# A change to a kernel

A Trainium2 kernel in raw Bass. Each change is traced through the code before it is run; then its result is given, and at the end why.

## The inputs

From the reference program:

~~~python
D_MODEL = 1024
BATCH = 1
SEQ = 128
DEPTH = 1
DEC_BATCH = 1
DEC_SEQ = 128
PAST_LEN = 128
GRID_W = 64
D_S5 = 768
S5_H = 16
N_S5_GROUPS = D_S5 // S5_H
S5_STATE = 64
D_FNET = D_MODEL - D_S5
N_FNET_GROUPS = 4
FNET_GW = D_FNET // N_FNET_GROUPS
N_EXPERTS = 32
TOP_K = 4
D_FF = D_MODEL
SWIGLU_LIMIT = 7.0
SWIGLU_ALPHA = 1.702
RMS_EPS = 1e-6
DT_MIN = 1e-3
DT_MAX = 1e-1
POS_TEMP = 10000.0
kernel_name = 'hymba_s5_fnet_moe_diffusion_step'
_drawn_inputs = setup_inputs
def setup_inputs(seed: int = 0) -> dict:
    key = jax.random.key(seed)
    ks = jax.random.split(key, 32)
    f32 = jnp.float32
    def nrm(k, shape, scale):
        return scale * jax.random.normal(k, shape, f32)
    G, P, H, E, D = N_S5_GROUPS, S5_STATE, S5_H, N_EXPERTS, D_MODEL
    lam_im = jnp.broadcast_to(jnp.pi * jnp.arange(P, dtype=f32), (DEPTH, 2, G, P)) + nrm(ks[7], (DEPTH, 2, G, P), 0.01)
    return {
        'x_prompt': nrm(ks[0], (BATCH, SEQ, D), 1.0),
        'x_sample': nrm(ks[1], (DEC_BATCH, DEC_SEQ, D), 1.0),
        'c': nrm(ks[2], (DEC_BATCH, D), 1.0),
        'state_s5_re': nrm(ks[3], (DEC_BATCH, DEPTH, 2, G, P), 0.3),
        'state_s5_im': nrm(ks[4], (DEC_BATCH, DEPTH, 2, G, P), 0.3),
        'c_ctx': nrm(ks[5], (D,), 1.0),
        'w_ada': nrm(ks[6], (DEPTH, D, 6 * D), D ** -0.5),
        'b_ada': nrm(ks[8], (DEPTH, 6 * D), 0.01),
        'norm1_g': 1.0 + nrm(ks[9], (DEPTH, D), 0.02),
        'w_in': nrm(ks[10], (DEPTH, D, D), D ** -0.5),
        's5_lam_re': -0.5 + nrm(ks[11], (DEPTH, 2, G, P), 0.01),
        's5_lam_im': lam_im,
        's5_log_dt': jax.random.uniform(ks[12], (DEPTH, 2, G), f32, math.log(DT_MIN), math.log(DT_MAX)),
        's5_b_re': nrm(ks[13], (DEPTH, 2, G, P, H), (2 * H) ** -0.5),
        's5_b_im': nrm(ks[14], (DEPTH, 2, G, P, H), (2 * H) ** -0.5),
        's5_c_re': nrm(ks[15], (DEPTH, 2, G, H, P), (2 * P) ** -0.5),
        's5_c_im': nrm(ks[16], (DEPTH, 2, G, H, P), (2 * P) ** -0.5),
        's5_d': nrm(ks[17], (DEPTH, D_S5), 1.0),
        's5_w_glu': nrm(ks[18], (DEPTH, D_S5, D_S5), D_S5 ** -0.5),
        'w_fnet': nrm(ks[19], (DEPTH, N_FNET_GROUPS, FNET_GW, FNET_GW), FNET_GW ** -0.5),
        'w_out': nrm(ks[20], (DEPTH, D, D), D ** -0.5),
        'norm2_g': 1.0 + nrm(ks[21], (DEPTH, D), 0.02),
        'w_router': nrm(ks[22], (DEPTH, D, E), D ** -0.5),
        'b_router': nrm(ks[23], (DEPTH, E), 0.01),
        'w_gate': nrm(ks[24], (DEPTH, E, D, D_FF), D ** -0.5),
        'b_gate': nrm(ks[25], (DEPTH, E, D_FF), 0.01),
        'w_up': nrm(ks[26], (DEPTH, E, D, D_FF), D ** -0.5),
        'b_up': nrm(ks[27], (DEPTH, E, D_FF), 0.01),
        'w_down': nrm(ks[28], (DEPTH, E, D_FF, D), D_FF ** -0.5),
        'b_down': nrm(ks[29], (DEPTH, E, D), 0.01),
        'norm_f_g': 1.0 + nrm(ks[30], (D,), 0.02),
    }
def setup_inputs(seed=0):
    import zlib
    import numpy as np
    out = dict(_drawn_inputs(seed))
    spreads = {}
    factors = {'s5_lam_re': 3.835,
     'b_router': 3.139,
     'b_gate': 8.0,
     'b_up': 8.0,
     'b_down': 8.0,
     'norm_f_g': 2.764}
    for name, (base, spread) in spreads.items():
        noise = np.random.default_rng([zlib.crc32(name.encode()), seed]).standard_normal(out[name].shape)
        drawn = base * np.exp(spread * noise) if base else spread * noise
        out[name] = __import__('jax').numpy.asarray(drawn.astype(out[name].dtype))
    for name, factor in factors.items():
        out[name] = (out[name] * factor).astype(out[name].dtype)
    return out
~~~

## The kernel

This version passes the check below. Parts that the changes do not touch are left out, as marked.

~~~python
import math
from contextlib import ExitStack
import numpy as np
import concourse.bass as bass
from concourse import mybir
F32 = mybir.dt.float32
BF16 = mybir.dt.bfloat16
I32 = mybir.dt.int32
ALU = mybir.AluOpType
ACT = mybir.ActivationFunctionType
AX = mybir.AxisListType
P = 128
D = 1024
L = 128
KD = D // P
CH = 4
NC = L // CH
# ... lines 18 to 23 left out
TC = 2 * NC
NE = 32
SL_ = 32
NR = NE + 4 * 2 * L // SL_
NRT = NR + 1
HALF = 512
QU = D // 4
MODW = 256
EPS = 1e-6
TWO_PI = 2.0 * math.pi
C1 = 6.28125
C2 = float(np.float32(np.round((TWO_PI - C1) * 2.0 ** 20) / 2.0 ** 20))
# ... lines 36 to 46 left out
def constant_tile(w_fnet):
    t = np.zeros((P, CW), np.float32)
    def put(name, a):
        t[:a.shape[0], _C[name][0]:_C[name][0] + a.shape[1]] = a
    put("ident", np.eye(P))
    put("ones", np.ones((P, P)))
    ssel = np.zeros((P, P))
    tok_stream = (np.arange(P) // NC) % 2
# ... lines 55 to 58 left out
    put("triu", np.triu(np.ones((P, P)), 1))
    r = np.arange(P)
    tt = CH * (r % NC) + r // NC
    ang = 2 * np.pi * np.outer(tt, tt) / L
    norm = 1.0 / np.sqrt(L * 64.0)
    put("cosL", np.cos(ang) * norm)
    put("sinL", np.sin(ang) * norm)
    ca = 2 * np.pi * np.outer(np.arange(64), np.arange(64)) / 64
    put("ccbd", np.kron(np.eye(2), np.cos(ca)))
    put("nscbd", -np.kron(np.eye(2), np.sin(ca)))
    put("iota", np.tile(np.arange(256.0), (P, 1)))
    put("eye", np.tile(np.eye(NE), (4, 1)))
    wf = np.zeros((P, 2, P), np.float32)
    for g in range(4):
        o = 64 * (g % 2)
        wf[o:o + 64, g // 2, o:o + 64] = w_fnet[0, g]
    put("wfbd", wf.reshape(P, 2 * P))
    return t
def position_table():
    t = np.arange(L)
    q = D // 4
    omega = (np.float32(1.0) / np.float32(10000.0) ** (np.arange(q, dtype=np.float32) / np.float32(q))).astype(np.float32)
    def emb(p):
# ... lines 82 to 88 stand in the diff
def channel_rows(w):
    return w.reshape(3, 8, 2, HS, -1).transpose(0, 2, 1, 3, 4).reshape(DS5, -1)
def by_partition(w, tiles):
    return w.reshape(tiles, P, -1).transpose(1, 0, 2).reshape(P, -1)
def laid_out(x):
    dp = lambda a: a[0, 0].transpose(0, 2, 1).reshape(P, G) if a.ndim == 5 else a[0].transpose(0, 2, 1).reshape(P, G)
    log_dt = np.repeat(x['s5_log_dt'][0][:, None, :], ST, axis=1).reshape(P, G)
    cond = np.stack([x['c_ctx'], x['c'][0]]).reshape(2, KD, P).transpose(2, 0, 1).reshape(P, 2 * KD)
    params = np.concatenate([dp(x['s5_lam_re']), dp(x['s5_lam_im']), dp(x['state_s5_re']), dp(x['state_s5_im']),
                             log_dt, cond], axis=1)
    b = np.stack([x['s5_b_re'][0], x['s5_b_im'][0]])
    bt = b.transpose(1, 3, 0, 2, 4).reshape(P, 2 * G * HS)
    c = np.stack([x['s5_c_re'][0], x['s5_c_im'][0]])
    ct = c.transpose(1, 4, 0, 2, 3).reshape(P, 2 * G * HS)
    rows = np.concatenate([x['b_ada'][0].reshape(6, 4, MODW), x['norm1_g'][0].reshape(1, 4, MODW),
                           x['norm2_g'][0].reshape(1, 4, MODW)]).transpose(1, 0, 2).reshape(4, 8 * MODW)
    skip = np.zeros((2, HS, NP, HS), np.float32)
    for h in range(HS):
        skip[:, h, :, h] = x['s5_d'][0].reshape(NP, 2, HS)[:, :, h].T
    w_ada = x['w_ada'][0].reshape(2, 4, P, 6, D).transpose(3, 0, 2, 1, 4).reshape(6, 2, P, 4 * D)
    w_glu = channel_rows(channel_rows(x['s5_w_glu'][0]).T).T
    w_out = np.concatenate([channel_rows(x['w_out'][0][:DS5]), x['w_out'][0][DS5:]])
    biases = np.concatenate([x['b_gate'][0], x['b_up'][0], x['b_down'][0]], axis=1)
    down = x['w_down'].reshape(1, NE, 4, P, 2, D).transpose(0, 1, 3, 2, 4, 5).reshape(1, NE, D, D)
    return [("constants", constant_tile(x['w_fnet'])), ("positions", position_table()),
            ("tokens", token_rows(x['x_prompt'][0], x['x_sample'][0])), ("params", params), ("b", bt), ("c", ct),
            ("rows", rows), ("skip", skip.reshape(2, HS, NP * HS)), ("w_ada", w_ada), ("w_in5", by_partition(x['w_in'][0][:, :DS5], KD)),
            ("w_inf", by_partition(x['w_in'][0][:, DS5:], KD)),
            ("w_glu", by_partition(w_glu, NCT)), ("w_out", by_partition(w_out, KD)),
            ("biases", np.tile(biases, (3, 1))), ("w_router", by_partition(x['w_router'][0], KD)),
            ("b_router", x['b_router']), ("w_gate", x['w_gate']), ("w_up", x['w_up']), ("w_down", down),
            ("norm_f_g", np.tile(x['norm_f_g'], (P, 1)))]
def build(nc, cst_d, pos_d, x_d, params_d, b_d, c_d, rows_d, skip_d, w_ada, w_in5, w_inf, w_glu, w_out, biases, w_router,
          b_router, w_gate, w_up, w_down, norm_f_g, y_prompt, y_sample, new_re, new_im):
    ctx = ExitStack()
    with ctx:
        BASE = 128 + SCRATCH
        SLOT = 4 * D * 4
        RING = BASE
        A_OFF = RING + 3 * SLOT
        B_OFF = A_OFF + 25344
# ... lines 130 to 133 left out
        X_OFF = RING + 11 * SLOT
        HT_OFF = X_OFF + 8192
        F_OFF = RING + NSLOT * SLOT
        def at(name, off, shape, dt=F32):
            n = int(np.prod(shape[1:])) * (2 if dt == BF16 else 4)
            assert off + n <= 229344, name
            return nc.alloc_sbuf_tensor_at(name, shape, dt, offset=off)
        ring = [at(f"ring{i}", RING + i * SLOT, [P, 4, D]) for i in range(NSLOT)]
        HOME = (((9, 10), (5, 6), (3, 4)), ((7, 8), (1, 2), (11, 0)))
        pairs = {a: at(f"pair{a}", RING + a * SLOT, [P, KD, D]) for a in (1, 3, 5, 7, 9)}
        spare = at("spare", D_OFF, [P, 4, D])
        gm = at("gm", A_OFF, [P, 2, G, CH, HS])
        SL = at("SL", A_OFF, [P, NC + 1, 2, 2 * G])
        prod = at("prod", B_OFF, [P, G, CH, HS])
        pos = at("pos", B_OFF + 12288, [P, 2, D])
        h_tok = at("h_tok", B_OFF + 12288, [P, 2, D])
        uc = at("uc", B_OFF + 12288, [64, G, CH, HS])
        KK = at("KK", B_OFF, [P, 5, NP, HS])
        ufT = at("ufT", B_OFF + 7680, [P, 2, 2, L])
        Zs = at("Zs", B_OFF + 9728, [P, 2, 2, 256])
        braw = at("braw", B_OFF, [96, 3, D])
# ... lines 155 to 158 left out
        SC = at("SC", C_OFF, [P, 2, 2, NP, 2 * NC])
        w5 = at("w5", RING, [P, KD, DS5])
        wfn = at("wfn", RING + KD * DS5 * 4, [P, KD, D - DS5])
        rb = at("rb", RING, [P, 3, D])
        h_mid = at("h_mid", RING + 12288, [P, D])
# ... lines 164 to 166 left out
        wout = at("wout", RING + SLOT, [P, KD, D])
        U = at("U", U_OFF, [P, NP, TC])
        scan_p = at("scan_p", U_OFF + 6144, [P, 2, 2 * G])
        x_tok = at("x_tok", X_OFF, [P, 2, D])
# ... lines 171 to 181 left out
        h2 = at("h2", F_OFF, [P, 2, D])
        Bt = at("Bt", F_OFF + 8192, [P, 2, G, HS])
        bias3 = at("bias3", F_OFF + 8192, [96, 3, D], BF16)
# ... lines 185 to 207 left out
        GA = MD + 6 * MODW * 4
# ... lines 209 to 225 left out
        cs = at("cs", GA + 3584, [P, 46])
        ss = at("ss", GA + 3584 + 192, [P, 8])
# ... lines 228 to 232 left out
        gfs = at("gfs", RING + HOME[0][0][0] * SLOT, [P, D])
        yo = at("yo", RING + SLOT, [P, 2, D])
# ... lines 235 to 239 left out
        mods_dram = nc.dram_tensor("mod_rows_kept", [2, 3, D], F32, kind="Internal").ap()
        S = {}
        def sem(name):
            if name not in S:
                S[name] = ctx.enter_context(nc.semaphore(name))
            return S[name]
# ... lines 246 to 259 left out
        bank_full = sem("bank_full")
        bank_drained = [sem(f"bank_drained{b}") for b in range(8)]
        def bank(stage, i=0):
            return ps[:, bank_of[first[stage] + i], :]
        def claim(pe, stage, i=0):
            n = first[stage] + i
            if turn_of[n]:
                pe.wait_ge(bank_drained[bank_of[n]], turn_of[n])
# ... lines 268 to 271 left out
        def drained(ins, stage, i=0):
            ins.then_inc(bank_drained[bank_of[first[stage] + i]], 1)
        def emptied(eng, stage, i=0):
            n = first[stage] + i
            eng.wait_ge(bank_drained[bank_of[n]], turn_of[n] + 1)
# ... lines 277 to 318 left out
            return (ring[a] if k < 4 else ring[b])[:, k % 4] if apart(turn, m) else pairs[a][:, k]
        def whole(w):
            return w.rearrange("(p k) c -> p (k c)", k=KD)
        def half(w, b):
            return w.rearrange("(p b k) c -> b p (k c)", p=P, b=2)[b]
        def lags(eng, g2, jj, i, n, x, m, signal):
            if n:
                r0 = 64 * g2
                eng.dma_start(T[r0 + 16 * jj:r0 + 16 * jj + 16, i:i + n, :, :].rearrange("p i k h -> p (i k h)"),
                              KK[r0 + 16 * x:r0 + 16 * x + 16, m:m + n, :, :].rearrange("p m k h -> p (m k h)"))\
                    .then_inc(sem(signal), 16)
        @block.sync
        def _(sp):
            def load(dst, src, s):
                sp.dma_start(dst, src).then_inc(sem(s), 16)
            def early(unit):
                h, turn = early_home[unit], early_turn[unit]
                if turn:
                    sp.wait_ge(early_used[h], turn)
                sp.dma_start(early_tile(unit)[:, :, :].rearrange("p k c -> p (k c)"), w_ada[unit[0], unit[1]])\
# ... lines 339 to 348 stand in the diff
                load(mod[s:P:32, :], rows_d[:, 0:6 * MODW], "rows_in")
                load(gains[s:P:32, :, :].rearrange("q n i -> q (n i)"), rows_d[:, 6 * MODW:8 * MODW], "rows_in")
            early((0, 0))
            early((0, 1))
            for h in range(2):
                sp.wait_ge(early_used[h], 1)
                load(w5[:, 4 * h:4 * h + 4, :].rearrange("p k c -> p (k c)"), w_in5[:, 4 * h * DS5:4 * (h + 1) * DS5], f"w5_in{h}")
            load(wfn[:, :, :].rearrange("p k c -> p (k c)"), w_inf, "wfn_in")
            for g2 in range(2):
                r0 = 64 * g2 + 32
                load(skip[r0:r0 + 16, :, :].rearrange("p k h -> p (k h)"), skip_d[g2], "skip_in")
            load(wrt[:, :, :].rearrange("p k e -> p (k e)"), w_router, "route_in")
            sp.wait_ge(early_used[SPARE], 1)
            for r in range(2):
                load(ca[:, r, 0, :, :].rearrange("p g h -> p (g h)"), c_d[:, r * G * HS:(r + 1) * G * HS], "c_in")
            early((2, 0))
            sp.wait_ge(bank_full, first["u1"] + 2)
            for unit in ((2, 1), (3, 0), (3, 1), (4, 0)):
                early(unit)
            sp.wait_ge(bank_full, first["uf"] + 1)
# ... lines 369 to 377 left out
            load(wglu[:, :, :].rearrange("p k c -> p (k c)"), w_glu, "wglu_in")
            sp.wait_ge(bank_full, first["yf"] + 1)
            load(brt[:, :], b_router, "route_in")
            sp.wait_ge(sem("T_in"), 16 * N_T)
            sp.wait_ge(sem("T_half_in"), 16 * N_T)
            load(braw[:, :, :].rearrange("p n d -> p (n d)"), biases, "braw_in")
            for i in (1, 2):
                sp.wait_ge(early_used[i], seen[i])
            load(wout[:, :, :].rearrange("p k c -> p (k c)"), w_out, "wout_in")
# ... lines 387 to 396 left out
            for s in range(2):
                load(mods_dram[s].rearrange("j (q i) -> q j i", q=4),
# ... lines 399 to 401 left out
            for b in range(4):
                load(rb[32 * b:32 * b + 32, :, :].rearrange("p n d -> p (n d)"),
                     mods_dram[b % 2:b % 2 + 1, 0:3, :].rearrange("s j d -> s (j d)").broadcast_to([32, 3 * D]), "rb_in")
# ... lines 405 to 452 left out
            load(gfs[:, :], norm_f_g, "gainf_in")
# ... lines 454 to 459 left out
            for j in (0, 1):
                store_tokens(sp, j)
            sp.wait_ge(sem("y_out"), 16 * 8)
        def loc_out(copy, b, i, d):
            kb, r, g2 = i // 4, i // 2 % 2, i % 2
            at0, rows = g2 * G + 16 * kb, slice(64 * d, 64 * d + 64)
            chunks = b[rows].rearrange("p (c x) -> p c x", x=16)
            return copy(SL[rows, 1:NC + 1, r, at0:at0 + 16], chunks[:, ::-1, :] if d else chunks)
        def uc_out(copy, b, tau, n, jj):
            return copy(uc[:, 24 * n:24 * n + 24, 2 * tau + jj, :],
                        b[64 * jj:64 * jj + 64, 0:384].rearrange("p (g h) -> p g h", h=HS))
        def zt_out(copy, b, kb):
            return copy(zT[:, 2 * kb:2 * kb + 2, :].rearrange("p g (j x) -> p j g x", j=CH),
                        b.rearrange("p (j g x) -> p j g x", j=CH, g=2))
        def one_stream(a, s):
            return a.rearrange("p (a s c) -> p a s c", s=2, c=NC)[:, :, s, :]
        def state_rows(copy, t, d):
            rows = slice(64 * d, 64 * d + 64)
            chunks = slice(NC - 1 - t, NC - 5 - t if t < NC - 4 else None, -1) if d else slice(t, t + 4)
            return copy(SC[rows, :, :, :, :].rearrange("p r g k (s c) -> p (r g k s) c", c=NC)[:, :, chunks],
# ... lines 480 to 488 stand in the diff
            for g2 in range(2):
                r0 = 64 * g2 + 32
                pool.tensor_tensor(KK[r0:r0 + 16, 0, :, :], KK[r0:r0 + 16, 0, :, :], skip[r0:r0 + 16, :, :], ALU.add)\
                    .then_inc(sem("skip_added"), 1)
            for jj in range(CH):
                lags(pool, 0, jj, 0, jj, 1, 5 - jj, "T_half_in")
                lags(pool, 0, jj, jj + 1, CH - 1 - jj, 0, 1, "T_half_in")
            pool.wait_ge(sem("skip_added"), 2)
            for jj in range(CH):
                lags(pool, 0, jj, jj, 1, 2, 0, "T_half_in")
            pool.wait_ge(sem("mod_sums"), 3)
            pool.tensor_tensor(mod[:, 4 * MODW:5 * MODW], mod[:, 4 * MODW:5 * MODW], gains[:, 1, :], ALU.mult)\
                .then_inc(sem("gs2_ready"), 1)
            pool.wait_ge(sem("mT_ready"), 1)
            for s in range(2):
                pool.tensor_tensor(wrs[:, :, s, :], wrt[:, :, :], modT2[:, 1, :, s].unsqueeze(2).broadcast_to([P, KD, NE]),
                                   ALU.mult).then_inc(sem("wrs_ready"), 1)
            pool.wait_ge(sem("rb_in"), 16 * 4)
            for tau in range(2):
                if tau:
                    pool.wait_ge(sem("h2_ready"), 2)
                    for b_ in range(2):
                        h = slice(b_ * HALF, (b_ + 1) * HALF)
                        pool.wait_ge(sem("x2_ready"), 3 + b_)
                        pool.tensor_tensor(h_mid[:, h], x_tok[:, tau, h], rb[:, 2, h], ALU.mult).then_inc(sem("hg_ready"), 1)
                else:
                    pool.wait_ge(sem("x2_ready"), 2)
                    pool.tensor_tensor(h_mid[:, :], x_tok[:, tau, :], rb[:, 2, :], ALU.mult).then_inc(sem("hg_ready"), 1)
                for b_ in range(2):
# ... lines 518 to 521 left out
                    pool.tensor_tensor(by_k, natural(h_mid[:, h]), natural(rb[:, 1, h]), ALU.add)\
# ... lines 523 to 527 left out
        def _(pe):
# ... lines 529 to 534 left out
            def mod_half(j, b_):
                out = mod_bank(j)
                w = early_wait(pe, (j, b_))
                for k in range(4):
                    kk = 4 * b_ + k
                    for q in range(4):
                        ins = pe.matmul(out[32 * q:32 * q + 32, :], cs[:, 2 * kk:2 * kk + 32],
                                        w[:, k, q * MODW:(q + 1) * MODW], start=(kk == 0), stop=(kk == 7 and j < 2),
                                        skip_group_check=True)
                ins.then_inc(early_used[early_home[j, b_]], 1)
                if b_ == 0:
                    return
                if j < 2:
                    pe.wait_ge(early_used[early_home[j, b_]], early_turn[j, b_] + 1)
                    pe.sem_inc(sem("mod_filled"), 1)
                    return
                for q in range(4):
                    ins = pe.matmul(out[32 * q:32 * q + 32, :], ident[:, 32 * q:32 * q + 32], mod[:, j * MODW:(j + 1) * MODW],
                                    start=False, stop=True, skip_group_check=True)
                ins.then_inc(sem("mod_filled"), 1)
# ... lines 555 to 573 left out
            mod_half(1, 0)
            mod_half(1, 1)
            pe.wait_ge(sem("h_ready"), 2)
            for i in range(4):
                b = claim(pe, "hT", i)
                for k in range(2):
                    for tau in range(2):
                        ins = tr(b[:, k * 256 + tau * P:k * 256 + (tau + 1) * P],
                                 h_tok[:, tau, (2 * i + k) * P:(2 * i + k + 1) * P])
                full(ins)
            mod_half(0, 0)
            mod_half(0, 1)
            pe.wait_ge(sem("gm_ready"), 1)
            for i in range(2):
                gt_bank(0, "gt0", i, i)
            pe.wait_ge(sem("mod_rows"), 2)
            b = claim(pe, "m1T")
            turn_rows(b[:, 0:256], 1)
            full(turn_rows(b[:, 256:512], 0))
            def project(n):
                for tau in range(2):
                    b = claim(pe, f"u{n}", tau)
                    for k in range(KD):
                        if n == 0 and tau == 0:
                            if k % 4 == 0:
                                pe.wait_ge(sem(f"w5_in{k // 4}"), 16)
                            pe.wait_ge((sem("hT_act"), sem("hT_dve"))[k // 2 % 2], 2 * (k % 2 + 1) + 4 * (k // 4))
                        ins = pe.matmul(b[:, 0:384], hT[:, k, tau * P:(tau + 1) * P], w5[:, k, n * 384:(n + 1) * 384],
                                        start=(k == 0), stop=(k == KD - 1))
                    full(ins)
            project(0)
            for i in range(4):
                gt_bank(0, "gt0b", i, 2 + i)
            pe.wait_ge(sem("gm_ready"), 2)
# ... lines 608 to 613 stand in the diff
                for n in range(8):
# ... lines 615 to 622 stand in the diff
            for kb in range(3):
                for r in range(2):
                    banks = [claim(pe, "loc", 4 * kb + 2 * r + g2) for g2 in range(2)]
                    for n in range(8):
                        k = 8 * kb + n
                        for g2 in range(2):
                            rows = slice(64 * g2, 64 * g2 + 64)
                            o = banks[g2].rearrange("p (c n s) -> p n s c", n=8, s=2)
                            ins = pe.matmul(o[:, n], GT[rows, r, k, :], U[rows, k, :].rearrange("p (s c) -> p s c", c=NC),
                                            start=True, stop=True)
                            if n == 7:
                                full(ins)
            mod_half(2, 1)
            mod_half(3, 0)
            pe.wait_ge(sem("wfn_in"), 16)
            b = claim(pe, "uf")
            for t in range(2):
                for k in range(KD):
                    ins = pe.matmul(b[:, t * 256:(t + 1) * 256], wfn[:, k, t * P:(t + 1) * P], hT[:, k, :],
                                    start=(k == 0), stop=(k == KD - 1))
            full(ins)
            mod_half(3, 1)
# ... lines 645 to 663 left out
            mod_half(4, 0)
            pe.wait_ge(sem("Zs_ready"), 2)
            b = claim(pe, "yf")
            for t in range(2):
                for s in range(2):
                    o = b[:, t * 256:(t + 1) * 256].rearrange("p (j s c) -> p s j c", s=2, c=NC)[:, s]
# ... lines 670 to 672 left out
            mod_half(4, 1)
            mod_half(5, 0)
            mod_half(5, 1)
# ... lines 676 to 685 left out
            pe.wait_ge(sem("states_laid"), NC // 2)
# ... lines 687 to 697 left out
            pe.wait_ge(sem("state"), NC)
            b = claim(pe, "fin")
            for r in range(2):
                ins = tr(b[0:G, r * P:(r + 1) * P], SL[:, NC, r, 0::2])
# ... lines 702 to 747 left out
            def turn_x2(b, tau, i):
                for n in range(4):
                    kt = 4 * i + n
                    ins = tr(b[:, n * P:(n + 1) * P], x_tok[:, tau, kt * P:(kt + 1) * P])
# ... lines 752 to 879 left out
            for bb_ in range(8):
                if uses[bb_]:
                    pe.wait_ge(bank_drained[bb_], uses[bb_])
# ... lines 883 to 890 left out
            with pe.Fori(1, LAST) as pair:
                for turn in range(2):
                    e = 2 * pair + turn
                    with pe.Fori(round_start(e), round_start(e + 1)) as R:
                        expert_round(R, pair, turn)
            with pe.Fori(round_start(NE - 2), round_start(NE - 1)) as R:
                expert_round(R, LAST, 0)
            with pe.Fori(round_start(NE - 1), round_start(NE)) as R:
                expert_round(R, LAST, 1, last=True)
            scatter(pe.value_load(tbl[0:1, 2 * NRT + NE:2 * NRT + NE + 1], min_val=NE, max_val=NR) - 1)
        @block.scalar
        def _(act):
            def copy_signal(dst, src, stage, i, s):
                drained(act.copy(dst, src), stage, i)
                emptied(act, stage, i)
                act.sem_inc(sem(s), 1)
            act.wait_ge(sem("params_in"), 16)
            act.activation(sc[:, 1, :], PT[:, 192:240], ACT.Exp).then_inc(sem("dt_ready"), 1)
            act.wait_ge(sem("er_ready"), 1)
            act.activation(sc[:, 4, :], sc[:, 3, :], ACT.Exp).then_inc(sem("mag_ready"), 1)
# ... lines 911 to 919 stand in the diff
            def per_stream(a):
                return a.rearrange("p (k g) -> p g k", g=2).unsqueeze(3).broadcast_to([P, 2, NP, 2])
            def a4(x, r):
                return a4c[:, x, r, :].rearrange("p (g k s) -> p g k s", g=2, s=2)
            act.copy(a4(0, 0), per_stream(Ap[:, 0, 4, :])).then_inc(sem("tables_laid"), 1)
# ... lines 925 to 939 stand in the diff
                emptied(act, stage, i)
                act.sem_inc(sem("GT_ready"), 1)
            act.wait_ge(sem("tables_laid"), 6)
            for i in range(2):
                gt_out(0, "gt0", i, i)
            act.wait_ge(sem("modT1_ready"), 2)
            for k in (0, 1, 4, 5):
                b = filled(act, "hT", k // 2)[:, (k % 2) * 256:(k % 2 + 1) * 256]
                for s in range(2):
                    act.activation(one_stream(hT[:, k, :], s), one_stream(b, s), ACT.Identity, scale=modT1[:, 0, k, s:s + 1],
                                   bias=modT1[:, 1, k, s:s + 1]).then_inc(sem("hT_act"), 1)
                if k % 2 == 1:
                    act.wait_ge(sem("hT_act"), 4 * (k // 4 + 1))
                    act.sem_inc(bank_drained[bank_of[first["hT"] + k // 2]], 1)
            def uc_halves(n):
                for tau in range(2):
                    b = filled(act, f"u{n}", tau)
                    uc_out(act.copy, b, tau, n, 0).then_inc(sem("uc_ready"), 1)
                    drained(uc_out(act.copy, b, tau, n, 1), f"u{n}", tau)
                    emptied(act, f"u{n}", tau)
                    act.sem_inc(sem("uc_ready"), 1)
            uc_halves(0)
            for i in range(4):
# ... lines 963 to 969 stand in the diff
            act.copy(bb[bwd, :, :, 1, :], gm[bwd, :, :, 0, :]).then_inc(sem("bb_laid"), 1)
            act.copy(bb[fwd, 0, :, 2, :], gm[fwd, 0, :, 3, :]).then_inc(sem("bb_laid"), 1)
            act.copy(bb[bwd, 0, :, 2, :], gm[bwd, 0, :, 0, :]).then_inc(sem("bb_laid"), 1)
            act.mul(bb[fwd, 1, :, 2, :], gm[fwd, 1, :, 3, :], -1.0).then_inc(sem("bb_laid"), 1)
            act.mul(bb[bwd, 1, :, 2, :], gm[bwd, 1, :, 0, :], -1.0).then_inc(sem("bb_laid"), 1)
            uc_halves(1)
            act.wait_ge(sem("bb_laid"), 6)
            act.sem_inc(sem("bb_ready"), 1)
            for i in range(3):
                b = filled(act, "U", i)
                copy_signal(U[:, 8 * i:8 * i + 8, :], b.rearrange("p (k x) -> p k x", x=TC), "U", i, "U_ready")
            for i in range(12):
                loc_out(act.copy, filled(act, "loc", i), i, 0).then_inc(sem("loc_ready_act"), 1)
            def mod_sum(j):
                act.wait_ge(sem("mod_filled"), max(j, 3) + 1)
                act.activation(mod[:, j * MODW:(j + 1) * MODW], mod_bank(j), ACT.Identity, bias=1.0 if j == 4 else 0.0)\
                    .then_inc(sem("mod_sums"), 1)
            act.wait_ge(sem("ca_ready"), 1)
            b = filled(act, "uf")
            for t in range(2):
                ins = act.copy(ufT[:, t, :, :].rearrange("p s (j c) -> p s j c", c=NC),
                               b[:, t * 256:(t + 1) * 256].rearrange("p (j s c) -> p s j c", s=2, c=NC))
# ... lines 992 to 1057 left out
            act.activation(ss[:, 2:3], ss[:, 4:5], ACT.Sqrt)
# ... lines 1059 to 1064 left out
            def norm2(tau):
                act.wait_ge(sem("x2_ready"), 2 * tau + 2)
                act.activation(h2[:, tau, :], x_tok[:, tau, :], ACT.Square, scale=D ** -0.5, accum_out=ss[:, tau:tau + 1])\
                    .then_inc(sem("ss_ready"), 1)
                act.wait_ge(sem("ss_ready"), 3 + tau)
                act.activation(ss[:, 4 + tau:5 + tau], ss[:, tau:tau + 1], ACT.Sqrt, bias=EPS).then_inc(sem("rms_ready"), 1)
            def scale_row(tau):
                act.wait_ge(sem("rs_ready"), tau + 2)
                for b_ in range(2):
                    h = slice(b_ * HALF, (b_ + 1) * HALF)
                    act.wait_ge(sem("hg_ready"), 1 if tau == 0 else 2 + b_)
                    act.mul(h_mid[:, h], h_mid[:, h], ss[:, 6 + tau:7 + tau]).then_inc(sem("hr_ready"), 1)
# ... lines 1077 to 1084 left out
            for dq in range(4):
                act.wait_ge(bank_drained[dq], uses[dq])
                act.copy(ps[:, dq, :].rearrange("p (t c) -> p t c", t=2), x_tok[:, :, dq * QU:(dq + 1) * QU])\
# ... lines 1088 to 1098 left out
            with act.Fori(0, total) as R:
                act.wait_ge(sem("gcl_ready"), R + 1)
                act.activation(sgm[:, :], gcl[:, :], ACT.Sigmoid, scale=1.702).then_inc(sem("sgm_ready"), 1)
                empty_x(R + 1)
                act.wait_ge(sem("sel_turned"), R + 1)
                for st in range(2):
                    act.activation(one_stream(selT[:, :], st), one_stream(pS, st), ACT.Identity,
                                   accum_out=slot_w[:, st:st + 1]).then_inc(sem("selT_ready"), 1)
            act.activation(ss[:, 2:3], ss[:, 6:7], ACT.Sqrt)
            act.wait_ge(sem("scattered"), total + 1)
            for tau in range(2):
                for h in range(2):
                    if h or tau:
                        act.wait_ge(sem("xg_ready"), 2 * tau + h)
                    act.activation(sq_end[:, 2 * tau + h, :].rearrange("p (q c) -> p q c", q=2), out_half(h)[:, :, tau, :], ACT.Square,
                                   scale=D ** -0.5, accum_out=rsm[:, tau, h:h + 1]).then_inc(sem("ss_ready"), 1)
                act.wait_ge(sem("ms_ready"), tau + 1)
                act.activation(ss[:, 4 + tau:5 + tau], ss[:, tau:tau + 1], ACT.Sqrt, bias=EPS).then_inc(sem("rms_ready"), 1)
# ... lines 1117 to 1122 left out
        def _(dve):
            n_ = [0]
            def link(ins):
                n_[0] += 1
                ins.then_inc(sem("dve_chain"), 1)
                dve.wait_ge(sem("dve_chain"), n_[0])
            def tt(o, a, b_, op):
                link(dve.tensor_tensor(o, a, b_, op))
            v = lambda i: sc[:, i, :]
            dve.wait_ge(sem("params_in"), 16)
            lr, li = PT[:, 0:48], PT[:, 48:96]
            link(dve.tensor_scalar(v(0), lr, -1e-4, None, ALU.min))
            dve.wait_ge(sem("dt_ready"), 1)
            tt(v(3), v(0), v(1), ALU.mult)
            dve.sem_inc(sem("er_ready"), 1)
            tt(v(2), li, v(1), ALU.mult)
            link(dve.tensor_scalar(v(5), v(2), 1.0 / TWO_PI, ROUND_MAGIC, ALU.mult, ALU.add))
            link(dve.tensor_scalar(v(5), v(5), -ROUND_MAGIC, None, ALU.add))
            link(dve.scalar_tensor_tensor(out=v(6), in0=v(5), scalar=-C1, in1=v(2), op0=ALU.mult, op1=ALU.add))
            link(dve.scalar_tensor_tensor(out=v(6), in0=v(5), scalar=-C2, in1=v(6), op0=ALU.mult, op1=ALU.add))
            link(dve.scalar_tensor_tensor(out=v(6), in0=v(5), scalar=-C3, in1=v(6), op0=ALU.mult, op1=ALU.add))
            link(dve.tensor_scalar(v(6), v(6), 3.1415925, -3.1415925, ALU.min, ALU.max))
            link(dve.tensor_scalar(v(7), v(6), -1.0, None, ALU.mult))
            tt(v(7), v(7), v(6), ALU.max)
# ... lines 1147 to 1153 stand in the diff
            tt(v(10), v(0), v(0), ALU.mult)
            tt(v(11), li, li, ALU.mult)
            tt(v(10), v(10), v(11), ALU.add)
            link(dve.reciprocal(v(10), v(10)))
            link(dve.memset(Ap[:, 0, 0, :], 1.0))
            link(dve.memset(Ap[:, 1, 0, :], 0.0))
            dve.wait_ge(sem("mag_ready"), 1)
            dve.wait_ge(sem("sin_ready"), 1)
            A = lambda r, m: Ap[:, r, m, :]
            tt(A(0, 1), v(4), v(9), ALU.mult)
            tt(A(1, 1), v(4), v(8), ALU.mult)
            def cmul(ore, oim, ar, ai, br, bi, t):
                tt(ore, ar, br, ALU.mult)
                tt(t, ai, bi, ALU.mult)
                tt(ore, ore, t, ALU.subtract)
# ... lines 1169 to 1179 stand in the diff
            tt(v(13), v(13), v(10), ALU.mult)
            tt(v(14), A(1, 1), v(0), ALU.mult)
            tt(v(5), v(12), li, ALU.mult)
            tt(v(14), v(14), v(5), ALU.subtract)
            tt(v(14), v(14), v(10), ALU.mult)
# ... lines 1185 to 1194 stand in the diff
            def mod_rows(j, gain=None):
                dve.wait_ge(sem("mod_filled"), (2, 1)[j])
                m = mod[:, j * MODW:(j + 1) * MODW]
                tt(m, mod_bank(j), m, ALU.add)
                if gain is not None:
# ... lines 1200 to 1208 stand in the diff
            tt(gm[:, 0], gm[:, 0], prod[:, :, :, :], ALU.subtract)
            dve.sem_inc(sem("gm_ready"), 1)
            mod_rows(0)
            m1T = filled(dve, "m1T").rearrange("p (j k q r) -> p j k q r", j=2, k=2, q=4)
            for j in range(2):
# ... lines 1214 to 1219 stand in the diff
                    dve.tensor_scalar(one_stream(hT[:, k, :], s), one_stream(b, s), modT1[:, 0, k, s:s + 1],
                                      modT1[:, 1, k, s:s + 1], ALU.mult, ALU.add).then_inc(sem("hT_dve"), 1)
                if k % 2 == 1:
                    dve.wait_ge(sem("hT_dve"), 4 * (k // 4 + 1))
                    dve.sem_inc(bank_drained[bank_of[first["hT"] + k // 2]], 1)
            tt(gm[:, 1], wr, bi, ALU.mult)
            tt(prod[:, :, :, :], wi, br, ALU.mult)
            tt(gm[:, 1], gm[:, 1], prod[:, :, :, :], ALU.add)
            dve.sem_inc(sem("gm_ready"), 1)
            dve.wait_ge(sem("c_in"), 32)
            dve.wait_ge(sem("tables_laid"), 6)
            four = [P, CH, G, HS]
            ar, ai = (Aj[:, r, :, :].unsqueeze(3).broadcast_to(four) for r in range(2))
            cr, ci = (ca[:, r, 0, :, :].unsqueeze(1).broadcast_to(four) for r in range(2))
            re, im = ca[:, 0, 1:5, :, :], ca[:, 1, 1:5, :, :]
            t = prod[:, :, :, :].rearrange("p g j h -> p (g j h)").rearrange("p (m g h) -> p m g h", m=CH, g=G)
            tt(re, cr, ar, ALU.mult)
            tt(t, ci, ai, ALU.mult)
            tt(re, re, t, ALU.subtract)
            tt(im, cr, ai, ALU.mult)
# ... lines 1240 to 1249 left out
            for i in range(12):
                link(loc_out(dve.tensor_copy, filled(dve, "loc", i), i, 1))
                dve.wait_ge(sem("loc_ready_act"), i + 1)
                dve.sem_inc(bank_drained[bank_of[first["loc"] + i]], 1)
            def both(step):
                return SL[:, step, :, :]
            for step in range(NC):
                link(dve.tensor_tensor(scan_w[:, :, :, :], a4c[:, :, :, :],
                                       both(step).unsqueeze(1).broadcast_to([P, 2, 2, 2 * G]), ALU.mult))
                link(dve.tensor_tensor(scan_p[:, :, :], scan_w[:, 0, :, :], scan_w[:, 1, ::-1, :], ALU.add))
                dve.tensor_tensor(both(step + 1), both(step + 1), scan_p[:, :, :], ALU.add).then_inc(sem("state"), 1)
                dve.wait_ge(sem("state"), step + 1)
            state_rows(dve.tensor_copy, NC - 4, 1).then_inc(sem("states_laid"), 1)
# ... lines 1263 to 1277 left out
            def residual(tau, dh, stage, i=0):
# ... lines 1279 to 1281 left out
                dve.sem_inc(bank_drained[bank_of[first[stage] + i]], 1)
                tt(x_tok[:, tau, h], x_tok[:, tau, h], otmp[:, :], ALU.add)
                dve.sem_inc(sem("x2_ready"), 1)
            def scales(tau):
                dve.wait_ge(sem("rms_ready"), 2 + tau)
                link(dve.reciprocal(ss[:, 6 + tau:7 + tau], ss[:, 4 + tau:5 + tau]))
                dve.sem_inc(sem("rs_ready"), 1)
                tt(rsm[:, tau, :], lgc[:, NE:NE + 2], ss[:, 6 + tau:7 + tau].broadcast_to([P, 2]), ALU.mult)
            def logits(tau):
                b = filled(dve, f"lg{tau}")
                link(dve.scalar_tensor_tensor(out=lg[:, tau, :], in0=b[:, 0:NE], scalar=rsm[:, tau, 0:1], in1=lgc[:, 0:NE],
                                              op0=ALU.mult, op1=ALU.add))
                link(dve.scalar_tensor_tensor(out=lg[:, tau, :], in0=b[:, NE:2 * NE], scalar=rsm[:, tau, 1:2],
                                              in1=lg[:, tau, :], op0=ALU.mult, op1=ALU.add))
                dve.sem_inc(bank_drained[bank_of[first[f"lg{tau}"]]], 1)
# ... lines 1297 to 1314 left out
            dve.sem_inc(bank_drained[bank_of[first["xT2"]]], 1)
# ... lines 1316 to 1329 left out
            link(dve.tensor_reduce(cnt[:, 1:2], full_rounds[:, :], AX.X, ALU.add))
            dve.sem_inc(sem("rounds_ready"), 1)
            link(dve.scalar_tensor_tensor(out=rank[:, :, :], in0=b[:, 0:2 * NE].rearrange("p (t e) -> p t e", e=NE),
                                          scalar=1.0, in1=gt[:, :, :], op0=ALU.add, op1=ALU.mult))
            dve.sem_inc(bank_drained[bank_of[first["rk"]]], 1)
            link(dve.tensor_scalar(rank[:, :, :], rank[:, :, :], -1.0, None, ALU.add))
# ... lines 1336 to 1339 left out
            tt(cnt[:, 4:5], b[0:NE, 0:1], cnt[:, 1:2], ALU.add)
            dve.sem_inc(bank_drained[bank_of[first["cu"]]], 1)
# ... lines 1342 to 1345 left out
            link(dve.tensor_reduce(r1c[:, 4:6], ex[:, :, :], AX.X, ALU.add))
            link(dve.reciprocal(r1c[:, 6:8], r1c[:, 4:6]))
# ... lines 1348 to 1353 left out
            dve.sem_inc(bank_drained[bank_of[first["tb"]]], 1)
# ... lines 1355 to 1375 left out
            with dve.Fori(0, total) as R:
# ... lines 1377 to 1385 left out
                dve.scalar_tensor_tensor(out=upc[:, :], in0=upc[:, :], scalar=1.0, in1=gcl[:, :], op0=ALU.add,
# ... lines 1387 to 1401 left out
                dve.scalar_tensor_tensor(out=g2x[:, :], in0=gate2[1][:, :], scalar=slot_s[:, 1:2], in1=g2x[:, :],
                                         op0=ALU.mult, op1=ALU.add).then_inc(sem("g2x_ready"), 1)
# ... lines 1404 to 1412 left out
            def mean_square(tau):
                dve.wait_ge(sem("ss_ready"), 6 + 2 * tau)
                tt(ss[:, tau:tau + 1], rsm[:, tau, 0:1], rsm[:, tau, 1:2], ALU.add)
                dve.sem_inc(sem("ms_ready"), 1)
            def finish(tau):
                dve.wait_ge(sem("rms_ready"), 4 + tau)
                link(dve.reciprocal(ss[:, 6 + tau:7 + tau], ss[:, 4 + tau:5 + tau]))
                dve.wait_ge(sem("xg_ready"), 2 * tau + 2)
                link(dve.tensor_scalar(yo[:, tau, :], yo[:, tau, :], ss[:, 6 + tau:7 + tau], None, ALU.mult))
                dve.sem_inc(sem("y_ready"), 1)
            with_gain(0, 1)
            dve.wait_ge(sem("ss_ready"), 5)
# ... lines 1425 to 1428 left out
            dve.wait_ge(sem("ss_ready"), 7)
# ... lines 1430 to 1432 left out
_OUTS = [(1, L, D), (1, L, D), (1, 1, 2, G, ST), (1, 1, 2, G, ST)]
def kernel(**inputs):
# ... lines 1435 to 1438 left out
    for name, a in laid_out({k: np.asarray(v) for k, v in inputs.items()}):
        a = np.ascontiguousarray(a)
# ... lines 1441 to 1447 left out
~~~

## The check

Each version is built for the chip and then run in the instruction-level simulator with its race detector on. The run must end, and the outputs must be finite and agree with the reference within bounds. A version can fail by a data race, a semaphore race, a deadlock, NaN or inf, wrong values, a read of memory that it has not written, or a refusal by the build. The simulator fills memory that was never written with NaN and refuses most reads of bytes that still belong to an earlier tile. The race detector takes semaphore waits and drains, with what follows from them, as order. Queue order serves between TensorE's matmuls and transposes, except in the row-tile case below; on another engine it does not order a compute instruction's write after an earlier compute instruction's read, whatever the distance. It also counts as data races, when nothing orders them, two engines on one PSUM bank and 32-partition quadrant, reads included; two matmuls from different row tiles of one tiling mode into one bank and quadrant; and two Pool instructions in which different Q7 cores both read or both write the same 16 partitions, the cores being counted from each operand's start partition. A wait on an engine's compute instruction covers its earlier compute instructions. Most reads of SBUF or PSUM bytes last written under another tensor's name are refused, padding included.

## Change 1, to the kernel above

~~~diff
--- before.py
+++ after.py
@@ -82,7 +82,7 @@
         a = p.astype(np.float32)[:, None] * omega[None]
         return np.concatenate([np.sin(a), np.cos(a)], -1)
     lat = np.concatenate([emb(t // 64), emb(t % 64)], -1).astype(np.float32)
-    return token_rows(np.zeros((L, D), np.float32), lat)
+    return token_rows(np.zeros((L, D), np.float32), lat).reshape(2, 2, NC, 2 * D)[:, 1]
 def token_rows(ctx, lat):
     a = np.stack([ctx, lat]).reshape(2, NC, 2, 2, D)
     return a.transpose(3, 0, 1, 2, 4).reshape(P, 2 * D)
@@ -339,10 +339,12 @@
                     .then_inc(early_in[h], 16)
             load(PT[:, :], params_d, "params_in")
             load(cst[:, :], cst_d, "cst_in")
+            load(x_tok[:, :, :].rearrange("p t d -> p (t d)"), x_d, "x_in")
+            sp.wait_ge(sem("cleared"), 1)
+            for j in range(2):
+                load(pos[64 * j + 32:64 * j + 64, :, :].rearrange("p t d -> p (t d)"), pos_d[j], "pos_in")
             early((1, 0))
-            load(x_tok[:, :, :].rearrange("p t d -> p (t d)"), x_d, "x_in")
             early((1, 1))
-            load(pos[:, :, :].rearrange("p t d -> p (t d)"), pos_d, "pos_in")
             load(Bt[:, :, :, :].rearrange("p r g h -> p (r g h)"), b_d, "b_in")
             sp.wait_ge(sem("cleared"), 4)
             for s in range(2):
@@ -480,9 +482,12 @@
                         SL[rows, t:t + 4, :, :].rearrange("p t r x -> p (r x) t"))
         @block.gpsimd
         def _(pool):
+            pool.memset(pos[:, :, :], 0.0).then_inc(sem("cleared"), 1)
+            pool.memset(cs[:, :], 0.0).then_inc(sem("cleared"), 1)
             pool.memset(mod[:, :], 0.0).then_inc(sem("cleared"), 1)
             pool.memset(gains[:, :, :], 0.0).then_inc(sem("cleared"), 1)
-            pool.memset(cs[:, :], 0.0).then_inc(sem("cleared"), 1)
+            pool.wait_ge(sem("pos_added"), 1)
+            pool.wait_ge(sem("Fj_ready"), 1)
             pool.memset(bb[:, :, :, :, :], 0.0).then_inc(sem("cleared"), 1)
             pool.wait_ge(sem("skip_in"), 32)
             pool.wait_ge(sem("KK_ready"), 4)
@@ -608,6 +613,8 @@
             for i in range(6):
                 gt_bank(1, "gt1", i, i)
             project(1)
+            pe.wait_ge(bank_drained[6], 1)
+            mod_half(2, 0)
             pe.wait_ge(sem("uc_ready"), 8)
             for i in range(3):
                 b = claim(pe, "U", i)
@@ -615,8 +622,6 @@
                     k = 8 * i + n
                     ins = tr(b[:, n * 64:(n + 1) * 64], uc[:, 2 * k:2 * k + 2, :, :].rearrange("p g j h -> p (g j h)"))
                 full(ins)
-            pe.wait_ge(bank_drained[6], 1)
-            mod_half(2, 0)
             pe.wait_ge(sem("U_ready"), 3)
             pe.wait_ge(sem("GT_ready"), 12)
             pe.wait_ge(sem("bb_ready"), 1)
@@ -911,9 +916,18 @@
             act.activation(sc[:, 15, 0:16], PT[:, 240:256], ACT.Sigmoid).then_inc(sem("sig_ready"), 1)
             act.wait_ge(sem("angle_ready"), 1)
             act.activation(sc[:, 8:10, :], sc[:, 6:8, :], ACT.Sin).then_inc(sem("sin_ready"), 1)
+            act.wait_ge(sem("pos_added"), 1)
+            for tau in range(2):
+                act.activation(h_tok[:, tau, :], x_tok[:, tau, :], ACT.Square, scale=D ** -0.5, accum_out=ss[:, tau:tau + 1])\
+                    .then_inc(sem("ss_ready"), 1)
+            act.wait_ge(sem("ss_ready"), 2)
+            act.activation(ss[:, 4:6], ss[:, 0:2], ACT.Sqrt, bias=EPS).then_inc(sem("rms_ready"), 1)
             act.wait_ge(sem("powers"), 1)
             act.copy(P4[0:64, :, :, :], Ap[0:64, :, 3::-1, :]).then_inc(sem("P4_ready"), 1)
             act.copy(P4[64:128, :, :, :], Ap[64:128, :, 0:4, :]).then_inc(sem("P4_ready"), 1)
+            act.wait_ge(sem("rs_ready"), 1)
+            for tau in range(2):
+                act.mul(h_tok[:, tau, :], x_tok[:, tau, :], ss[:, 6 + tau:7 + tau]).then_inc(sem("h_ready"), 1)
             copy_signal(cst[:, _C["ccbd"][0]:_C["ccbd"][0] + 512], filled(act, "m12"), "m12", 0, "m12_ready")
             act.copy(Aj[0:64, :, :, :], Ap[0:64, :, 1:5, :]).then_inc(sem("tables_laid"), 1)
             act.copy(Aj[64:128, :, :, :], Ap[64:128, :, 4:0:-1, :]).then_inc(sem("tables_laid"), 1)
@@ -925,15 +939,6 @@
             act.copy(a4(0, 1), per_stream(Ap[:, 0, 4, :])).then_inc(sem("tables_laid"), 1)
             act.copy(a4(1, 0), per_stream(Ap[:, 1, 4, :])).then_inc(sem("tables_laid"), 1)
             act.mul(a4(1, 1), per_stream(Ap[:, 1, 4, :]), -1.0).then_inc(sem("tables_laid"), 1)
-            act.wait_ge(sem("pos_added"), 1)
-            for tau in range(2):
-                act.activation(h_tok[:, tau, :], x_tok[:, tau, :], ACT.Square, scale=D ** -0.5, accum_out=ss[:, tau:tau + 1])\
-                    .then_inc(sem("ss_ready"), 1)
-            act.wait_ge(sem("ss_ready"), 2)
-            act.activation(ss[:, 4:6], ss[:, 0:2], ACT.Sqrt, bias=EPS).then_inc(sem("rms_ready"), 1)
-            act.wait_ge(sem("rs_ready"), 1)
-            for tau in range(2):
-                act.mul(h_tok[:, tau, :], x_tok[:, tau, :], ss[:, 6 + tau:7 + tau]).then_inc(sem("h_ready"), 1)
             def gt_out(r, stage, i, at):
                 b = filled(act, stage, i)
                 drained(act.copy(GT[:, r, 4 * at:4 * at + 4, :], b.rearrange("p (k x) -> p k x", x=P)), stage, i)
@@ -963,7 +968,7 @@
                 gt_out(0, "gt0b", i, 2 + i)
             for i in range(6):
                 gt_out(1, "gt1", i, i)
-            act.wait_ge(sem("cleared"), 4)
+            act.wait_ge(sem("cleared"), 5)
             act.wait_ge(sem("gm_ready"), 2)
             fwd, bwd = slice(0, 64), slice(64, 128)
             act.copy(bb[fwd, :, :, 0, :], gm[fwd, :, :, 3, :]).then_inc(sem("bb_laid"), 1)
@@ -1147,7 +1152,7 @@
             link(dve.tensor_scalar(v(7), v(7), -1.0, math.pi / 2, ALU.mult, ALU.add))
             dve.sem_inc(sem("angle_ready"), 1)
             dve.wait_ge(sem("sig_ready"), 1)
-            dve.wait_ge(sem("cleared"), 4)
+            dve.wait_ge(sem("cleared"), 2)
             tt(cs[:, 0:16].rearrange("p (k s) -> p s k", s=2), PT[:, 240:256].rearrange("p (s k) -> p s k", s=2),
                sc[:, 15, 0:16].rearrange("p (s k) -> p s k", s=2), ALU.mult)
             dve.sem_inc(sem("cs_ready"), 1)
@@ -1169,11 +1174,18 @@
                 tt(oim, ar, bi, ALU.mult)
                 tt(t, ai, br, ALU.mult)
                 tt(oim, oim, t, ALU.add)
+            dve.wait_ge(sem("x_in"), 16)
+            dve.wait_ge(sem("pos_in"), 32)
+            tt(x_tok[:, :, :], x_tok[:, :, :], pos[:, :, :], ALU.add)
+            dve.sem_inc(sem("pos_added"), 1)
             cmul(A(0, 2), A(1, 2), A(0, 1), A(1, 1), A(0, 1), A(1, 1), v(5))
             cmul(A(0, 3), A(1, 3), A(0, 2), A(1, 2), A(0, 1), A(1, 1), v(5))
             cmul(A(0, 4), A(1, 4), A(0, 2), A(1, 2), A(0, 2), A(1, 2), v(5))
             dve.sem_inc(sem("powers"), 1)
             link(dve.tensor_scalar(v(12), A(0, 1), -1.0, None, ALU.add))
+            dve.wait_ge(sem("rms_ready"), 1)
+            link(dve.reciprocal(ss[:, 6:8], ss[:, 4:6]))
+            dve.sem_inc(sem("rs_ready"), 1)
             tt(v(13), v(12), v(0), ALU.mult)
             tt(v(5), A(1, 1), li, ALU.mult)
             tt(v(13), v(13), v(5), ALU.add)
@@ -1185,10 +1197,7 @@
             dve.wait_ge(sem("P4_ready"), 2)
             bc = lambda a: a.unsqueeze(1).broadcast_to([P, CH, G])
             cmul(Fj[:, 0], Fj[:, 1], bc(v(13)), bc(v(14)), P4[:, 0], P4[:, 1], sc[:, 5:9, :])
-            dve.wait_ge(sem("x_in"), 16)
-            dve.wait_ge(sem("pos_in"), 16)
-            tt(x_tok[:, :, :], x_tok[:, :, :], pos[:, :, :], ALU.add)
-            dve.sem_inc(sem("pos_added"), 1)
+            dve.sem_inc(sem("Fj_ready"), 1)
             dve.wait_ge(sem("b_in"), 16)
             wr, wi = (Fj[:, r, :, :].rearrange("p j g -> p g j").unsqueeze(3).broadcast_to([P, G, CH, HS]) for r in range(2))
             br, bi = (Bt[:, r, :, :].unsqueeze(2).broadcast_to([P, G, CH, HS]) for r in range(2))
@@ -1200,9 +1209,6 @@
                     link(dve.scalar_tensor_tensor(out=m, in0=m, scalar=1.0, in1=gains[:, gain, :], op0=ALU.add, op1=ALU.mult))
                 dve.sem_inc(sem("mod_rows"), 1)
             tt(gm[:, 0], wr, br, ALU.mult)
-            dve.wait_ge(sem("rms_ready"), 1)
-            link(dve.reciprocal(ss[:, 6:8], ss[:, 4:6]))
-            dve.sem_inc(sem("rs_ready"), 1)
             tt(prod[:, :, :, :], wi, bi, ALU.mult)
             dve.wait_ge(sem("rows_in"), 16 * 4)
             mod_rows(1, 0)
@@ -1214,6 +1220,7 @@
                 link(dve.tensor_copy(modT1[:, j, :, :].rearrange("p (q k) s -> p k q s", k=2), m1T[:, j, :, :, 0:2]))
                 dve.sem_inc(sem("modT1_ready"), 1)
             dve.sem_inc(bank_drained[bank_of[first["m1T"]]], 1)
+            dve.wait_ge(sem("tables_laid"), 6)
             for k in (2, 3, 6, 7):
                 b = filled(dve, "hT", k // 2)[:, (k % 2) * 256:(k % 2 + 1) * 256]
                 for s in range(2):
~~~

### Trace

1. Hunks in order.
 - `position_table` returns half the rows, `[2, NC, 2D]`.
 - SP loads x earlier. It waits `cleared` 1, then makes two `pos` loads on partitions 32-63 and 96-127. `early((1, 0))` and `early((1, 1))` follow.
 - Pool: new `pos` memset; `cs` memset moved to second; two waits before the `bb` memset.
 - PE: `mod_half(2, 0)` and its bank 6 wait move ahead of the U transposes.
 - ACT: the norm of x moves up, around the P4 copies. The wait for `bb` becomes `cleared` 5.
 - DVE: `cleared` 4 becomes 2; the position add and the reciprocal move up; `Fj_ready` is new; a `tables_laid` wait stands before the hT loop.

2. Do the two loads carry the right rows? `token_rows` makes axes (2, stream, 32, 2, D), so partition = 64*j + 32*stream + c. `.reshape(2, 2, NC, 2 * D)[:, 1]` keeps stream 1: j=0 is rows 32-63, j=1 is rows 96-127. The destination slice is `pos[64 * j + 32:64 * j + 64]`, 32 rows of 2048 values, and `pos_d[j]` is `[32, 2048]`. The other rows were zeros in the table and are zeros from the memset, so values match.

3. Is the `pos` memset ordered with the loads? SP waits `cleared` 1. The increments come from Pool alone: pos 1, cs 2, mod 3, gains 4, bb 5. A wait on one Pool compute instruction covers its earlier compute instructions, and no later one can supply the first count. DVE waits `pos_in` 32, which is both loads at full count, as the Trainium skill's DMA page requires (16 each), plus `x_in` 16. All rows of `pos` are written under that name.

4. The other thresholds on `cleared`. DVE at 2 needs `cs`, the second memset. SP at 4 before the `mod` and `gains` rows covers both memsets. ACT at 5 covers `bb`. DVE no longer waits directly for `mod` and `gains`; `mod_rows(1, 0)` stands after `rows_in` 64, and those four loads were issued after SP saw 4. The order follows through that chain.

5. Can the new waits form a cycle? Pool reaches 4 before it blocks on `pos_added`. SP needs only 1 and 4. DVE passes `mag_ready` and `sin_ready`, which ACT signals before its own `pos_added` wait, then adds and signals. ACT squares, waits `ss_ready` 2 (its own), and gives `rms_ready` 1. DVE meanwhile runs three `cmul` calls, signals `powers`, then waits `rms_ready` 1, which ACT gives without needing `powers`. ACT next takes `powers`, makes the P4 copies, and waits `rs_ready` 1. DVE gives that before its `P4_ready` 2 wait. Each wait is fed by something earlier. `Fj_ready` follows `P4_ready`, and Pool then clears `bb`. ACT's wait for 5 comes after the gt outputs; Pool's path to it needs nothing from that point on.

6. `h_tok` and `pos` share B_OFF+12288. Square writes `h_tok` only after `pos_added`, which follows the linked DVE read of `pos`. The later `act.mul` rewrites `h_tok` after `ss_ready` 2, so Square has finished. It reads `ss[:, 6:8]` after `rs_ready`, which follows the linked reciprocal. PE reads `h_tok` after `h_ready` 2. Could P4 or Fj lie on these bytes? Before the change `pos` was loaded early and read after Fj, so it lived through both.

7. What did the old `h_ready` carry? ACT used to issue the tables before the norm, so `h_ready` 2 placed hT after the Ap reads. Now hT can be ready while ACT still copies tables. ACT's own hT writes stand after its wait on `tables_laid` 6. DVE's hT writes get the new `dve.wait_ge(sem("tables_laid"), 6)`: two Aj copies and four a4 copies make 6. ACT reaches them without anything later in DVE; they need only the m12 bank from PE. DVE's `modT1` writes come before that wait, and the address of `modT1` is not printed, so no overlap can be asserted.

8. `h_ready` also used to follow the m12 copy, and PE's `mod_half(0, 0)` comes after `h_ready`. Claimed banks use `bank_drained`, unaffected. The `mod_bank` mapping and PE's m12 lines are left out; whether mod 0 meets the m12 bank is not visible.

9. `mod_half(2, 0)` ahead of U. Its own wait `bank_drained[6]` 1 moves with it. It reads `cs` and early tile (2, 0). SP issues that load before `sp.wait_ge(bank_full, first["u1"] + 2)`, so it does not depend on U. With b_ = 0 it returns before reading `mod`; `mod_half(2, 1)` stays in place. Would the wait hang if bank 6's first turn were a U bank? It would, but `bank_of` is left out. Counting the stages printed before U gives m12 1, hT 4, gt0 2, m1T 1, u0 2, gt0b 4, gt1 6, u1 2, which is 22 claims over at most eight banks, so an earlier first turn is likely. A second turn before U would have shown as a higher count. TensorE queue order then keeps this group ahead of `mod_half(2, 1)`.

10. Does the later `bb` memset hit anything? `bb` was zeroed at the start and had to keep its zeros until ACT's copies, so no other tensor used its bytes between. ACT writes `bb` after `cleared` 5, and PE reads after `bb_ready`.

11. Remaining items. The DVE add reads two SBUF tensors starting at partition 0. Square with an accumulator output and Sqrt are moved unchanged. Counts of `ss_ready`, `rms_ready`, `rs_ready` and `h_ready` keep their totals. Scratch `v(5)` is reused only through linked instructions. The pool memsets all start at partition 0, so each Q7 core keeps its own partitions.

12. Weighing. The printed lines show no fault. The riskiest access is the hT write on DVE, which lost its order after the table copies; the added `tables_laid` wait closes it. What stays open is the unprinted bank mapping for bank 6 and for mod 0 against m12. A pass is the forecast.

Verdict before the run: it passes the check (chance of passing: 75 in 100).

### Result

The version passed the check.

## Why change 1 passed

A near version failed with a data race:

~~~text
RaceCondition: Single-core race (core 0)
WRITE(hT_96) without proper synchronization with prior op READ(Ap_94) which is Activation instruction #13, but this WRITE is only synchronized with Activation instructions through #12.
Prior Instruction I-2591 : ACT TensorCopy out=[dt.float32@Aj_100_set:[[384, 64], [1, 384]]] in=[dt.float32@Ap_94_set+48:[[480, 64], [240, 2], [1, 192]]]  update:S[tables_laid]++1
[cut]
~~~

From that version to this one:

~~~diff
--- before.py
+++ after.py
@@ -1221,4 +1221,5 @@
                 dve.sem_inc(sem("modT1_ready"), 1)
             dve.sem_inc(bank_drained[bank_of[first["m1T"]]], 1)
+            dve.wait_ge(sem("tables_laid"), 6)
             for k in (2, 3, 6, 7):
                 b = filled(dve, "hT", k // 2)[:, (k % 2) * 256:(k % 2 + 1) * 256]
~~~

The place that could most easily have broken is the `hT` write on the Vector engine. In the earlier kernel ACT issued the two `h_tok` products, which raise `h_ready`, after all six table copies. PE waits `h_ready` 2 before the "hT" transposes, so whatever waited for those transposes also came after the copies' reads of `Ap`. The change moves the products ahead of the copies, and `h_ready` no longer carries that order.

The near version lacks only the `dve.wait_ge(sem("tables_laid"), 6)` in front of DVE's `hT` loop. Its message names a write of `hT` against an ACT copy from `Ap` into `Aj`, instruction #13, with order only through #12. Counting the printed ACT instructions makes #12 the m12 copy and #13 `act.copy(Aj[0:64, :, :, :], Ap[0:64, :, 1:5, :])`, the first table copy. The writer is likely DVE, since the added line waits there. That `hT` and `Ap` share bytes follows from the message, as their offsets are not printed.

Two `Aj` copies and four `a4` copies make the 6. ACT's own `hT` writes stand after its own wait for 6. The deciding rule, that only semaphore waits and drains, with what follows from them, count as order between engines, comes from the check; the message shows it applied.

On a chip. No chip run of this version is shown, and a pass in the simulator leaves that open.

The trace in hindsight. The forecast was right. Step 7 decided it: it saw that moving the products takes the table copies out of the `h_ready` order, and closed it with the added wait, whose count of 6 recounts correctly. Step 7 could not see that `hT` shares bytes with `Ap`; the near version's message supplies that. Steps 8 and 9 rest on left-out lines (`mod_bank`, `bank_of`), and step 9's "would have shown as a higher count" is a guess. The pass settles for the simulator that neither the early `mod_half(2, 0)` nor the bank of mod 0 breaks the check.

To carry over. When work that raises a semaphore is moved ahead of other instructions on its engine, list what consumers of that semaphore also got ordered after, and check that each lost order between conflicting accesses, such as a write over bytes those instructions still read, is still carried by a wait or an explicit drain, or by what follows from them.
